# A change to a kernel

A Trainium2 kernel in raw Bass. Each change is traced through the code before it is run; then its result is given, and at the end why.

## The inputs

From the reference program:

~~~python
D_MODEL = 1024
BATCH = 1
SEQ = 512
DEPTH = 2
PLE_DIM = 256
N_EVEN = (DEPTH + 1) // 2
N_ODD = DEPTH // 2
RG_WIDTH = 512
RG_BLOCKS = 8
RG_BLOCK = RG_WIDTH // RG_BLOCKS
RG_CONV = 4
RG_C = 8.0
ML_HEADS = 4
ML_HEAD_DIM = 128
ML_WIDTH = ML_HEADS * ML_HEAD_DIM
ML_CONV = 4
ML_CHUNK = 64
HY_IN = 2 * RG_WIDTH + 4 * ML_WIDTH + 2 * ML_HEADS
HY_MIX = RG_WIDTH + ML_WIDTH
AT_HEADS = 16
AT_KV_HEADS = 4
AT_HEAD_DIM = 64
WINDOW = 128
ROPE_THETA = 10000.0
AT_QKV = (AT_HEADS + 2 * AT_KV_HEADS) * AT_HEAD_DIM
FF_DIM = 3 * D_MODEL
FF_CONV = 3
EPS = 1e-6
N_MIXERS = 4
MACARON_W = 0.5
D_FF = 2816
ROPE_BASE = 10000.0
REL_BUCKETS = 32
REL_MAX_DIST = 128
MLA_HEADS = 16
MLA_Q_RANK = 384
MLA_KV_RANK = 256
MLA_NOPE = 64
MLA_ROPE = 32
MLA_V = 64
MLA_Q_BLOCK = 128
RWKV_HEAD = 64
RWKV_HEADS = D_MODEL // RWKV_HEAD
RWKV_DECAY_LORA = 64
RWKV_A_LORA = 64
RWKV_GATE_LORA = 160
RWKV_GN_EPS = 64e-5
MOBA_HEADS = 16
MOBA_HEAD_DIM = D_MODEL // MOBA_HEADS
MOBA_BLOCK = 256
def setup_inputs(seed=0):
    out = dict(first_inputs(seed))
    for name, value in second_inputs(seed + 1).items():
        if name != "x":
            out[name + "_2"] = value
    return out
def setup_inputs(seed=0):
    import zlib
    import numpy as np
    out = dict(_drawn_inputs(seed))
    spreads = {}
    factors = {'norm_ple': 4.528,
     'rg_b_a': 8.0,
     'rg_b_x': 8.0,
     'ml_conv_b': 6.232,
     'at_q_norm': 8.0,
     'at_k_norm': 8.0,
     'at_sinks': 4.555,
     'ff_conv_b': 3.777,
     'mla_q_norm_2': 8.0,
     'mla_kv_norm_2': 4.984,
     'rwkv_wd1_2': 5.166,
     'rwkv_wd2_2': 4.75,
     'rwkv_a0_2': 4.839,
     'rwkv_gn_w_2': 12.382,
     'rwkv_gn_b_2': 29.003,
     'rwkv_k_k_2': 2.773,
     'rwkv_r_k_2': 3.326}
    for name, (base, spread) in spreads.items():
        noise = np.random.default_rng([zlib.crc32(name.encode()), seed]).standard_normal(out[name].shape)
        drawn = base * np.exp(spread * noise) if base else spread * noise
        out[name] = jnp.asarray(drawn.astype(out[name].dtype))
    for name, factor in factors.items():
        out[name] = (out[name] * factor).astype(out[name].dtype)
    return out
~~~

## The kernel

This version passes the check below. Parts that the changes do not touch are left out, as marked.

~~~python
from contextlib import ExitStack
import numpy as np
import concourse.bass as bass
from concourse import mybir
F32 = mybir.dt.float32
I32 = mybir.dt.int32
ALU = mybir.AluOpType
ACT = mybir.ActivationFunctionType
AX = mybir.AxisListType.X
P = 128
T = 512
NB = T // P
DB = 1024 // P
RING = 3
TILE = 16
GROUPS = 24
# ... lines 17 to 23 left out
def stage(name, products, smalls, blocks):
    STAGES.append((name, products, smalls, blocks))
# ... lines 26 to 36 left out
def ple(n):
    stage(f"norm{n}", 0, 0, 0)
# ... lines 39 to 51 stand in the diff
stage("norm7", 0, 0, 0)
stage("mla_in", 6, 3, 6 * DB)
stage("mla_q", 12, 4, 3 * 16)
# ... lines 55 to 61 stand in the diff
stage("rw_in", 24 + 2 + 16 + 2, 8 + 32 + 8, 24 * DB + 2 * DB + 16 + 2 * DB)
stage("rw", 7 * 16 - 4, 8 * 16 - 4 + 15, 0)
stage("rw_g", 8, 1 + 8, 16)
# ... lines 65 to 68 left out
    at, m, s, w = {}, 0, 0, 0
    for name, products, smalls, blocks in STAGES:
        at[name] = (m, s, w)
# ... lines 72 to 74 left out
AT = starts()
# ... lines 76 to 79 left out
DOWNS = {0: DB, 1: FF1, 3: DB, 4: FF1, 6: FF2, 7: DB, 8: FF2, 9: FF2, 11: FF2}
OUTS = (0, 3, 7)
PARTS = ("P1", "P2", "P6", "P5", "P7", "P4", "P3")
PARTS_TAKEN = ("P6", "P7", "P5", "P4", "P3")
LAST_PARTS = ("P1", "P2", "P6", "P7", "P4", "P5", "P3")
LAST = DB // 2 - 1
# ... lines 86 to 95 left out
def stream():
    tiles, place, skipped, plain = [], {}, 0, None
    for name, _, _, blocks in STAGES:
        w, n = AT[name][2], int("".join(c for c in name if c.isdigit()) or -1)
        if name == f"up{n}" and n in QUARTERED:
            for p in range(QUARTERED[n]):
                of = []
                for b in range(TILE * p, TILE * p + TILE):
# ... lines 104 to 106 left out
                    else:
                        of.append((b - TILE * p, 1, at))
                tiles.append(((name, p), of))
# ... lines 110 to 116 stand in the diff
                        at = w + skipped + (2 * q + e) * ff + k
                        if n in CONVOLVED:
                            at = AT[f"up{n}"][2] + skipped + 48 * (2 * FF1 * DB // 24 + 2 * q + e) + k
# ... lines 120 to 125 stand in the diff
            order = range(blocks)
            if name == "hy_in":
                order = [b for first, n_blocks in HY_PARTS.values() for b in range(first, first + n_blocks)]
# ... lines 129 to 136 left out
            for b in order:
                quarter = b % 8 // 2 if name == "rw_g" and b % 2 else None
# ... lines 139 to 142 left out
                if plain is None or plain == TILE:
                    tiles.append((None, []))
                    plain = 0
# ... lines 146 to 168 left out
def plain_tiles(n):
# ... lines 170 to 176 stand in the diff
        whole = ("P1", "P2") if q == 0 and n in CONVOLVED else ()
        order += [(tiles * q + c, what) for what in whole for c in range(tiles)]
        early = [(c, "P3") for c in range(2)] if whole else []
# ... lines 180 to 184 left out
def up_parts(ff):
    first = [(p, what) for what in ("P1", "P2") for p in range(2)]
    first += [(0, what) for what in ("P3", "P5", "P6", "P7", "P4")] + [(1, what) for what in PARTS[2:]]
    return first + [(p, what) for p in range(2, ff) for what in PARTS]
def sum_buffers():
    place, before, last, turn = {}, {}, {}, 0
# ... lines 191 to 201 left out
        place[name, p], before[name, p] = turn, last.get(turn)
        last[turn], turn = (name, p), 1 - turn
    return place, before
SUM_BUFFER, SUMS_BEFORE = sum_buffers()
# ... lines 206 to 216 left out
def part_order():
    part, taken, copied = {}, {}, {}
    for n, ff in DOWNS.items():
        up, down = f"up{n}", f"down{n}"
        if n in OUTS:
            pass
        elif n in CONVOLVED:
# ... lines 224 to 232 left out
        else:
# ... lines 234 to 242 left out
                copied[up, p, "act"] = len(copied)
# ... lines 244 to 250 stand in the diff
    return part, taken, copied
PART, TAKEN, COPIED = part_order()
def ada_block(g):
    n, first = divmod(g, GROUPS)
# ... lines 255 to 309 left out
def build(nc, io):
    with ExitStack() as ctx:
# ... lines 312 to 314 left out
        def S(name):
            if name not in names:
                names[name] = ctx.enter_context(nc.semaphore(name))
            return names[name]
        X = sb("residual", DB, T)
        H = sb("normed", DB, T)
        A = sb("area_a", 24, T)
        B = sb("area_b", 24, T)
        ring = sb("weight_ring", RING, TILE * P)
        TM = sb("temporary", 4, T)
        SQ = sb("squares", 2, T)
        RB = sb("rstd", T)
        PT = sb("per_layer_input", 2, T)
        D = sb("area_d", 10, T)
# ... lines 329 to 342 left out
        def const(name, j=0, n=P):
            return C[:, CAT[name] + j * n:CAT[name] + (j + 1) * n]
        product_full, small_full = S("product_full"), S("small_full")
# ... lines 346 to 349 left out
        def sbank(s):
            return bank[4 + s % 4]
        def full(eng, m):
            eng.wait_ge(product_full, m + 1)
        def done(eng, m):
            eng.wait_ge(product_done[m % 4], m // 4 + 1)
        def sfull(eng, s):
            eng.wait_ge(small_full, s + 1)
        def sdone(eng, s):
            eng.wait_ge(small_done[s % 4], s // 4 + 1)
        landed = [S(f"tile_landed{j}") for j in range(RING)]
        tile_used = S("tile_used")
        X_T = io["x"]
# ... lines 363 to 369 stand in the diff
            return ple_gate(n, 6) + 2 * at
# ... lines 371 to 375 left out
        ROOT, RSTD = SM[:, 88:92], SM[:, 92:96]
        part_full, part_taken, part_copied = S("part_full"), S("part_taken"), S("part_copied")
        weight_sums = S("weight_sums")
        def part_is_full(eng, name, p, what):
            eng.wait_ge(part_full, PART[name, p, what] + 1)
        def part_is_taken(eng, name, p, what):
            eng.wait_ge(part_taken, TAKEN[name, p, what] + 1)
        def part_is_copied(eng, name, p, what):
            eng.wait_ge(part_copied, COPIED[name, p, what] + 1)
        def tile_landed(eng, n):
            eng.wait_ge(landed[n % RING], 16 * landings(n))
        def tile_weights(n):
            return ring[:, n % RING, :].rearrange("p (b c) -> p b c", c=P)
        def sums_of(name, p):
            place = SUM_BUFFER[name, p]
# ... lines 391 to 395 left out
        HALF = T // 2
# ... lines 397 to 405 left out
        def conv_down_sum(which, i):
            if which == 0:
                return h_halves[:, i, :]
# ... lines 409 to 415 stand in the diff
        def out_source(n, k):
            parts = OUT_SOURCE[n]
            each = DB // len(parts)
            return parts[k // each][:, k % each, :]
# ... lines 420 to 426 left out
        def part_bank(what, beside=False):
# ... lines 428 to 434 stand in the diff
                eng.wait_ge(S("ple_added"), (DB + 2) * (n // 6) + k + 1 + (2 if k >= 6 else 0))
# ... lines 436 to 444 stand in the diff
            name = UPDATE[n]
            if quartered_before(n):
                part_is_taken(eng, name, LAST, ("P2", "P4", "P5", "P3")[at])
# ... lines 448 to 454 stand in the diff
        def ada_weights(g):
# ... lines 456 to 469 left out
        def hy_in(what, j=0):
            return AT["hy_in"][0] + HY_PRODUCTS[what] + j
        HY_SMALL = {}
        for what, heads in (("rg", range(8)), ("columns", (0,)), ("rows", range(8)), ("scores", (0, 1)), ("sums", (0,)),
                            ("scores", (2,)), ("sums", (1,)), ("square", (0,)), ("scores", (3,)), ("sums", (2,)),
                            ("square", (1,)), ("sums", (3,)), ("square", (2, 3))):
# ... lines 476 to 478 left out
        def hy_small(what, hd=0, part=0):
# ... lines 480 to 522 left out
        low_scratch = nc.dram_tensor("low_scratch", (P, 64 * P), F32).ap()
        inverse_scratch = nc.dram_tensor("inverse_scratch", (2, 2, P, 1024), F32).ap()
        def rw_in(what, j=0):
# ... lines 526 to 528 left out
        def mixed_with(what, k):
            place = ("k", "w1", "a1", "g", "v", "r").index(what)
# ... lines 531 to 536 left out
        def by_head(x):
            return x.rearrange("p (e t) -> p e t", t=P)
# ... lines 539 to 545 left out
            (columns_of[:, 32 * n:32 * n + 32].rearrange("p (j c) -> p j c", c=NB) for n in range(5))
        CARRY = SM[:, 0:32].rearrange("p (j c) -> p j c", c=NB)
# ... lines 548 to 555 stand in the diff
        TO_Y = [[H[:, 3 * q + 1 + half, :] for half in range(2)] for q in range(2)]
        flat = D[:, 6:9, :].rearrange("p a t -> p (a t)")
# ... lines 558 to 576 left out
        def _(sp):
# ... lines 578 to 580 left out
            tiles = io["weights"]
            rw_tile = PLACE[AT["rw_in"][2] + RW_PARTS["k"][0]][0]
            def gather_low(g):
# ... lines 584 to 587 left out
                for b in range(4):
                    source = low_scratch[32 * b:32 * b + 32, 16 * g * P:16 * (g + 1) * P]\
                        .rearrange("s (q t) -> q s t", t=P)[:, :, 32 * b:32 * b + 32]
                    first = 32 * b + 16 * (g % 2)
# ... lines 592 to 598 left out
            def load_step(i):
# ... lines 600 to 607 left out
                for n, into in ((0, D32), (1, D32T)):
                    for b in range(4):
# ... lines 610 to 612 left out
                        sp.dma_start(by_head(into[i % 2])[rows, :, rows], source).then_inc(S(f"step_landed{i % 2}"), 16)
# ... lines 614 to 651 left out
        def _(po):
# ... lines 653 to 659 left out
            for h in range(4):
                for j in range(NB):
                    po.wait_ge(S("ml_exp"), 4 * h + j + 1)
                    w = B[:, 12 + 4 * (h % 2) + j, j * P:(j + 1) * P]
                    po.tensor_tensor(w, w, const("upto"), ALU.mult).then_inc(S("ml_masked"), 1)
            def weight_sums_of(n):
                for name, t in QUARTER_NAMES:
# ... lines 667 to 670 left out
                    ni = 4 if name == f"up{n}" else parts[t % len(parts)][1] // 2
# ... lines 672 to 681 left out
                    po.tensor_tensor(s2, s1, w11, ALU.subtract).then_inc(S("pool_sum"), 1)
                    po.tensor_tensor(s3, w11, w21, ALU.subtract).then_inc(S("pool_sum"), 1)
                    po.wait_ge(S("pool_sum"), 3 * g + 3)
# ... lines 685 to 691 stand in the diff
            for k in range(DB):
# ... lines 693 to 698 left out
            for v in range(32):
                lo = 0 if v >= 8 else P
                po.wait_ge(S("at_one_over"), v // 2 + 1)
                for e in range(2):
                    w = at_probs(v)[:, 256 * e + lo:256 * e + 256]
                    one = at_columns("one", v // 2)[:, 2 * (v % 2) + e:2 * (v % 2) + e + 1]
# ... lines 705 to 711 stand in the diff
            x_updated(po, 7, 6)
# ... lines 713 to 717 left out
            for v in range(16 * NB):
                po.wait_ge(S("mla_one_over"), v // 2 + 1)
                w = mla_probs(v)
                one = mla_columns("one", v // 2)[:, v % 2:v % 2 + 1]
# ... lines 722 to 728 stand in the diff
                low, x = small_blocks[h], inverses[h]
                if h == 0:
                    full(po, rw_in("k", 0))
# ... lines 732 to 776 left out
        def _(pe):
            at = {"m": 0, "s": 0, "w": 0, "free_inc": 0, "tiles": []}
            def mm(out, lhsT, rhs, start, stop, inc=None):
                i = pe.matmul(out, lhsT, rhs, start=start, stop=stop)
                if inc is not None:
                    i.then_inc(inc, 1)
                elif at["free_inc"]:
                    i.then_inc(tile_used, at["free_inc"])
                    at["free_inc"] = 0
# ... lines 786 to 796 left out
                if tile not in at["tiles"]:
                    at["tiles"].append(tile)
# ... lines 799 to 801 left out
                stay = [t for t in at["tiles"] if t >= PLACE[w][0]]
# ... lines 803 to 842 left out
            def half_sum(n, half):
                if half == 0:
                    pe.wait_ge(small_done[3], at["s"] // 4)
                    pe.wait_ge(S("half_added"), n)
                    mm(half_bank(n, 0)[:, half0], const("ones"), RB[:, half0], True, False)
                    pe.wait_ge(S("half_squares"), 4 * (n - 1) + 2)
                    slot = x_order(n).index(last_halves(n)[1][0]) % 2
                    mm(half_bank(n, 0)[:, half0], const("ones"), SQ[:, slot, half0], False, True, S("norm_summed"))
                    return
                out = half_bank(n, half)[:, 0:2]
                if n in (3, 7, 10):
                    pe.wait_ge(small_done[2], (at["s"] + 1) // 4)
                else:
                    pe.wait_ge(product_done[free_bank(n)], (at["m"] - free_bank(n) + 3) // 4)
                for x in range(3):
                    if x == 0:
                        pe.wait_ge(S("squares_added"), 5 * (n + 1))
                    else:
                        pe.wait_ge(S("half_squares"), 4 * (n - 1) + 2 * half + x)
                    for e in range(2):
                        t = 2 * half + e
                        source = RB[:, t * P:(t + 1) * P] if x == 0 else SQ[:, x - 1, t * P:(t + 1) * P]
                        last = x == 2 and e == 1
                        mm(out, source, const("pick", t, NB)[:, 2 * half:2 * half + 2], x == 0 and e == 0, last,
                           S("norm_summed") if last else None)
# ... lines 868 to 891 left out
            def project_out(n, rhs):
                w0 = at["w"]
# ... lines 894 to 899 stand in the diff
                    for k in range(DB):
                        if half and j == 6 and k == 4:
                            half_sum(n, 0)
                        mm(pbank(m)[:, cols], kept(w0 + DB * (j - 6) + k), rhs(k)[:, cols], k == 0, k == DB - 1,
                           product_full if k == DB - 1 else None)
                at["w"] = w0 + 2 * DB
# ... lines 906 to 952 left out
            def part(out, left, right, ni, begins, ends, ready=None):
                for i in range(ni):
# ... lines 955 to 961 stand in the diff
                        "P6": lambda i: s[:, 1, i, :], "P7": lambda i: s[:, 2, i, :], "P3": lambda i: s[:, 3, i, :]}
                right = {"P1": lambda i: source(2 * (i0 + i))[:, half0], "P2": lambda i: source(2 * (i0 + i) + 1)[:, half0],
                         "P3": lambda i: source(2 * (i0 + i) + 1)[:, half1],
# ... lines 965 to 970 stand in the diff
                    part_is_copied(pe, name, p, "p1")
                else:
                    part_is_taken(pe, name, p, what)
            def up(n):
# ... lines 975 to 978 left out
                for p, what in up_parts(ff):
# ... lines 980 to 982 left out
                    ready = None
                    if p == 0 and what in ("P1", "P2", "P3"):
                        ready = lambda i: pe.wait_ge(S("normed_ready"),
# ... lines 986 to 988 left out
                    if p == 0 and what in ("P5", "P6", "P7", "P4"):
                        pe.wait_ge(S("token_sums"), at_t + {"P5": 1, "P6": 2, "P7": 3, "P4": 4}[what])
# ... lines 991 to 1009 left out
            def down(n):
# ... lines 1011 to 1017 left out
                for t, what in down_parts(n):
# ... lines 1019 to 1030 left out
                    if q == 0 and conv and what in ("P1", "P2"):
                        ready = lambda i: part_is_taken(pe, f"up{n}", k + 2 * i + (what == "P2"), "MUL")
                    if q == 0 and not conv and what == "P1":
                        ready = lambda i: pe.wait_ge(S("hidden_ready"), at_h + k // 2 + i + 1)
# ... lines 1035 to 1038 left out
                    if t == 0 and conv and what in ("P6", "P7", "P4"):
                        pe.wait_ge(S("conv_hidden_sums"), at_s + {"P6": 2, "P7": 3, "P4": 4}[what])
                    if c == 0:
                        part_is_free(what, *((name, q - 1) if q else (f"up{n}", ff - 1)))
                    sums = conv_down_sum if conv else lambda j, i: down_sums(ff, j)[:, i, :]
# ... lines 1044 to 1049 left out
            def output(n, ready_of):
# ... lines 1051 to 1053 left out
                for q, what in down_parts(n):
# ... lines 1055 to 1059 left out
                    if q == 0 and what in ("P5", "P6", "P7", "P4"):
                        pe.wait_ge(S("out_sums"), sums_before + {"P5": 1, "P6": 2, "P7": 3, "P4": 4}[what])
                    ready = None
                    if q == 0 and what in ("P1", "P2", "P3"):
                        ready = lambda i: ready_of(2 * i + (what != "P1"), int(what == "P3"))
                    if q >= 2 or q == 1 and what not in ("P1", "P2"):
                        part_is_free(what, name, q - 1)
                    elif q == 0:
                        b = PARTS.index(what)
                        if b < 4:
                            pe.wait_ge(product_done[b], (at["m"] - b + 3) // 4)
# ... lines 1071 to 1080 stand in the diff
                ple_ahead(n, 1)
                half_sum(n, 1)
# ... lines 1083 to 1148 left out
            def sums(hd):
                for what in range(2):
                    s = small()
                    for j in range(NB):
                        if what == 0:
                            sdone(pe, hy_small("scores", hd, j))
                            done(pe, hy_in("v", j))
                        mm(sbank(s)[:, j * P:], A[:, 16 + j, hd * P:(hd + 1) * P] if what == 0 else const("ones"),
                           B[:, 12 + 4 * (hd % 2) + j, j * P:], j == 0, j == NB - 1, small_full if j == NB - 1 else None)
# ... lines 1158 to 1461 left out
            def low32(i):
# ... lines 1463 to 1485 stand in the diff
                sdone(pe, RW_SMALL["low64", i])
# ... lines 1487 to 1652 left out
        def _(act):
# ... lines 1654 to 1662 left out
            def stook(i, s):
                i.then_inc(small_done[s % 4], 1)
# ... lines 1665 to 1703 left out
            def norm(n, first=0):
                for i in range(first, 6):
                    square(n, i)
                ready_for(ACT.Sqrt)
                half_square(n, 0)
                half_square(n, 1)
                if n in (2, 5):
                    half_square(n, 2)
                    half_root(n, 0)
                    half_square(n, 3)
                    half_root(n, 1)
                    return
                half_root(n, 0)
                norm_tail(n)
# ... lines 1718 to 1723 left out
            def ada_load(g):
# ... lines 1725 to 1728 left out
                act.dma_start(w[:, 0:k * P], io["weights"][b // TILE][:, b % TILE * P:]).then_inc(ada_landed[g % 2], 16)
# ... lines 1730 to 1734 left out
            def up_gelu(n, layer):
# ... lines 1736 to 1741 left out
                for p in range(FF1):
# ... lines 1743 to 1745 left out
                    a(copy_of("p1", p), part_bank("P1", p == 1), ACT.Identity).then_inc(part_copied, 1)
# ... lines 1747 to 1758 left out
                add_copies(n, lambda q: [ada_load(GROUPS * layer + 18 + 2 * q + e) for e in range(2) if q < 3],
# ... lines 1760 to 1766 stand in the diff
                    part_is_full(act, name, 1 if n in OUTS and q == 0 else tiles * q + tiles - 1, "P1")
                    if q >= 2:
                        part_is_taken(act, name, q - 2, "P6")
                    a(copy_of("p1", q), part_bank("P1", beside), ACT.Identity).then_inc(part_copied, 1)
# ... lines 1771 to 1901 left out
            root(3)
# ... lines 1903 to 1909 stand in the diff
                act.wait_ge(S("angles"), 1)
# ... lines 1911 to 1914 left out
            m0 = AT["at_in"][0]
# ... lines 1916 to 1927 left out
            for w in range(16 + LAG - 1):
# ... lines 1929 to 1931 left out
                for half in range(2):
# ... lines 1933 to 1938 left out
                    if w >= LAG - 1:
# ... lines 1940 to 1944 left out
                        out, turned = (x.rearrange("p (e k) -> p e k", e=2)[:, :, 0 if v >= 8 else P:]
# ... lines 1946 to 1952 stand in the diff
            def up_silu(n):
                name, ff = f"up{n}", QUARTERED[n]
                for p in range(ff):
# ... lines 1956 to 1958 left out
                    a(copy_of("p1", p), part_bank("P1", p == 1), ACT.Identity).then_inc(part_copied, 1)
# ... lines 1960 to 1966 left out
            m0, s0 = AT["mla_in"][:2]
# ... lines 1968 to 1987 left out
            m0 = AT["mla_k"][0]
            for j in range(8):
                full(act, m0 + j)
                a(B[0:64, 2 * j, :], pbank(m0 + j)[0:64, :], ACT.Identity).then_inc(S("mla_even_copied"), 1)
            scale = float(96 ** -0.5)
            for w in range(8 * NB + MLAG - 1):
                for half in range(2):
# ... lines 1995 to 2002 left out
                    if w >= MLAG - 1:
# ... lines 2004 to 2007 left out
                            act.wait_ge(S("mla_summed"), v - 7)
# ... lines 2009 to 2015 stand in the diff
            norm(10, 6)
# ... lines 2017 to 2055 left out
            def copy_low(g, c):
# ... lines 2057 to 2065 left out
                act.dma_start(low_scratch[:, n * T:(n + 1) * T], staging(n)).then_inc(S(f"low_stored{n % 2}"), 16)
# ... lines 2067 to 2151 left out
        def _(dve):
# ... lines 2153 to 2162 left out
            def stook(i, s):
                i.then_inc(small_done[s % 4], 1)
# ... lines 2165 to 2195 left out
            def norm_ended(n):
                half_scaled(n, 0, 4, DB)
                half_rstd(n, 1)
                half_scaled(n, 1, 0, DB)
            def add_square(n, i):
                if 1 <= i < 6:
                    dve.wait_ge(S("square_ready"), square_count(n, i))
                    if i > 1:
                        dve.wait_ge(S("squares_added"), 5 * n + i - 1)
                    tt(RB[:, :], SQ[:, 0, :] if i == 1 else RB[:, :], SQ[:, i % 2, :], ALU.add).then_inc(S("squares_added"), 1)
# ... lines 2206 to 2305 left out
            def add_last(name, n, t, sub, between, rooted, begun):
# ... lines 2307 to 2309 left out
                def add(x, g, part):
                    return tt(x, x, part, ALU.add) if g is None else stt(x, part, g, x, ALU.mult, ALU.add)
# ... lines 2312 to 2315 left out
                add(x11, g1, part_bank("P2")).then_inc(part_taken, 1)
# ... lines 2317 to 2321 left out
                tt(u3, u2, part_bank("P7"), ALU.add).then_inc(part_taken, 1)
# ... lines 2323 to 2325 left out
                add(x21, g2, part_bank("P4")).then_inc(part_taken, 1)
# ... lines 2327 to 2330 left out
                add(x22, g2, part_bank("P5")).then_inc(part_taken, 1)
# ... lines 2332 to 2334 left out
                add(x12, g1, part_bank("P3")).then_inc(part_taken, 1)
            def add_quarters(name, q, t, sub, between):
                p1, u2, u3, u4 = (copy_of(what, q) for what in ("p1", "u2", "u3", "u4"))
                x11, x12, x21, x22 = (X[:, 2 * q + e, half] for e in range(2) for half in (half0, half1))
                g1, g2 = (None if sub is None else MODS[:, 24 * sub + 16 + 2 * q + e, :] for e in range(2))
                def add(x, g, part):
                    return tt(x, x, part, ALU.add) if g is None else stt(x, part, g, x, ALU.mult, ALU.add)
                part_is_copied(dve, name, q, "p1")
                own(add(x11, g1, p1))
                between()
                two = int(name[4:]) in OUTS and q < 2
                part_is_full(dve, name, 1 if two else t, "P2")
                add(x11, g1, part_bank("P2", two and q == 1)).then_inc(part_taken, 1)
                part_is_full(dve, name, t, "P6")
                tt(u2, p1, part_bank("P6"), ALU.add).then_inc(part_taken, 1)
                part_is_taken(dve, name, q, "P6")
                part_is_full(dve, name, t, "P5")
                own(tt(u4, u2, part_bank("P5"), ALU.add))
                own(add(x12, g1, u4))
                part_is_full(dve, name, t, "P7")
                tt(u3, u2, part_bank("P7"), ALU.add).then_inc(part_taken, 1)
                part_is_taken(dve, name, q, "P7")
                own(add(x22, g2, u3))
                add(x22, g2, part_bank("P5")).then_inc(part_taken, 1)
                own(add(x21, g2, u3))
                part_is_full(dve, name, t, "P4")
                add(x21, g2, part_bank("P4")).then_inc(part_taken, 1)
                part_is_full(dve, name, t, "P3")
                add(x12, g1, part_bank("P3")).then_inc(part_taken, 1)
            def add_out(n, sub=None):
                m0 = AT[UPDATE[n]][0]
                def add(m, k, cols):
                    full(dve, m)
                    x, part = X[:, k, cols], pbank(m)[:, cols]
                    if sub is None:
# ... lines 2370 to 2383 stand in the diff
                norm_ended(n)
            def add_quartered(name, sub, also=lambda: None):
                ff = DOWNS[int(name.removeprefix("down"))]
                tiles = len(chunks(ff))
                n = int(name.removeprefix("down")) + 1
                for q in range(DB // 2):
                    t, squares = tiles * q + tiles - 1, lambda: (add_square(n, 2 * q - 2), add_square(n, 2 * q - 1))
                    if q < LAST:
                        add_quarters(name, q, t, sub, squares)
                def begun():
                    half_scaled(n, 0, 0, 4)
                    also()
                add_last(name, n, t, sub, squares, lambda: half_rstd(n, 0), begun)
            def out_sums(n):
                sem, before, parts = S("out_sums"), 4 * OUTS.index(n), OUT_SOURCE[n]
                pairs = DB // 2 // len(parts)
                def each(operands, op):
                    for g, x in enumerate(parts):
                        own_pairs = slice(pairs * g, pairs * g + pairs)
                        b = [x[:, e:2 * pairs:2, half] for e in range(2) for half in (half0, half1)]
                        last = op(b, *(out_sum(n, j)[:, own_pairs, :] for j in operands))
                    last.then_inc(sem, 1)
# ... lines 2406 to 2412 stand in the diff
                for q in range(DB // 2):
# ... lines 2414 to 2584 left out
            branch(2)
            branch(3)
# ... lines 2587 to 2594 stand in the diff
            norm_ended(2)
            def angles():
# ... lines 2597 to 2612 left out
            m0 = AT["at_in"][0]
# ... lines 2614 to 2636 left out
            for w in range(16 + LAG + 1):
# ... lines 2638 to 2661 left out
                if w >= LAG + 1:
                    q = w - LAG - 1
                    n, g = q // 4, q % 4
                    for half in range(2):
# ... lines 2666 to 2668 left out
                        stook(dve.tensor_copy(B[rows, 4 + 2 * g:6 + 2 * g, n * P:(n + 1) * P],
                                              sbank(s)[rows, 0:256].rearrange("p (e t) -> p e t", e=2)), s)
# ... lines 2671 to 2678 stand in the diff
            norm_ended(5)
            mods = MODS[:, :, 0].rearrange("p (s w k) -> p s w k", w=3, k=8)
# ... lines 2681 to 2694 left out
            def up_silu(n):
# ... lines 2696 to 2704 left out
                for p in range(ff):
# ... lines 2706 to 2708 left out
                    tt(z_of(p)[:, half0], p1, part_bank("P2", p == 1), ALU.add).then_inc(part_taken, 1)
# ... lines 2710 to 2717 left out
                    tt(u3, u2, part_bank("P7"), ALU.add).then_inc(part_taken, 1)
                    part_is_taken(dve, name, p, "P7")
                    tt(UPPER[:, half1], u3, part_bank("P5"), ALU.add).then_inc(part_taken, 1)
                    part_is_full(dve, name, p, "P4")
                    tt(UPPER[:, half0], u3, part_bank("P4"), ALU.add).then_inc(part_taken, 1)
                    part_is_full(dve, name, p, "P3")
                    tt(z_of(p)[:, half1], u4, part_bank("P3"), ALU.add).then_inc(part_taken, 1)
# ... lines 2725 to 2727 left out
                tt(down_sums(ff, 2)[:, late:ff // 2, :], A[:, 2 * late + 1:ff:2, half0], down_sums(ff, 1)[:, late:ff // 2, :],
                   ALU.subtract).then_inc(S("hidden_ready"), 1)
# ... lines 2730 to 2768 left out
            m0 = AT["mla_k"][0]
            for j in range(8):
                odd_head(m0 + j, 8 + j + 1, B[0:64, 2 * j + 1, :])
            m0 = AT["mla_v"][0]
# ... lines 2773 to 2780 left out
            for w in range(8 * NB + MLAG + 1):
# ... lines 2782 to 2794 left out
                if w >= MLAG + 1:
                    q = w - MLAG - 1
                    dve.wait_ge(S("mla_summed"), 2 * q + 2)
# ... lines 2798 to 2805 stand in the diff
            up_silu(9)
# ... lines 2807 to 2812 left out
            def first_mix(k, half):
                b, cols, first = A[:, k, :], (half0, half1)[half], HALF if half else 1
# ... lines 2815 to 2908 left out
            def each(m):
                return m.unsqueeze(1).to_broadcast([P, 4, P])
# ... lines 2911 to 2925 stand in the diff
                stook(dve.tensor_copy(by_head(INVERSE_T[i % 2])[0:64, :, 64:128],
# ... lines 2927 to 3039 left out
    hy, at = i["hy_w_in"][0], i["at_w_qkv"][0]
# ... lines 3041 to 3113 left out
def kernel(**inputs):
# ... lines 3115 to 3135 left out
    for name, a in arrays.items():
        dt = I32 if name == "positions" else F32
        io[name] = nc.dram_tensor(f"in_{name}_dram", a.shape, dt, kind="ExternalInput").ap()
    io["out"] = nc.dram_tensor("out_dram", (1024, T), F32, kind="ExternalOutput").ap()
# ... lines 3140 to 3142 left out
~~~

## The check

Each version is built for the chip and then run in the instruction-level simulator with its race detector on. The run must end, and the outputs must be finite and agree with the reference within bounds. A version can fail by a data race, a semaphore race, a deadlock, NaN or inf, wrong values, a read of memory that it has not written, or a refusal by the build. The simulator fills memory that was never written with NaN and refuses most reads of bytes that still belong to an earlier tile.

## Change 1, to the kernel above

~~~diff
--- before.py
+++ after.py
@@ -39,13 +39,13 @@
     stage(f"ple{n}", 2 * DB - AHEAD + 4, 0, DB * (DB + 2))
 stage("norm0", 0, 0, 0)
 stage("hy_in", 12 + 2 + 4 + 4 + 4, 8 + 1 + 8 + 4 * 7, 12 * DB + 8 * DB + 8 + 4 * DB)
-stage("down0", 0, 0, DB * DB)
+stage("down0", 4, 0, DB * DB)
 first_ffn(1)
 ple(2)
 stage("norm3", 0, 0, 0)
 stage("at_in", 10 + 4, 2 * 10, 12 * DB + 2 * DB)
 stage("at", 32, 32 * 2, 0)
-stage("down3", 0, 0, DB * DB)
+stage("down3", 4, 0, DB * DB)
 first_ffn(4)
 ple(5)
 second_ffn(6)
@@ -55,7 +55,7 @@
 stage("mla_k", 8, 0, 16)
 stage("mla_v", 8, 0, 16)
 stage("mla", 0, 0, 0)
-stage("down7", 0, 0, DB * DB)
+stage("down7", 4, 0, DB * DB)
 second_ffn(8)
 second_ffn(9)
 stage("norm10", 0, 0, 0)
@@ -110,7 +110,7 @@
             plain = None
         elif name == f"down{n}" and n in DOWNS:
             ff = DOWNS[n]
-            for q in range(DB // 2):
+            for q in range(LAST if n in OUTS else DB // 2):
                 for c, (k, nk) in enumerate(chunks(ff)):
                     of = []
                     for e in range(2):
@@ -120,6 +120,11 @@
                         of.append((8 * e, nk, at))
                     tiles.append(((name, len(chunks(ff)) * q + c), of))
             plain = None
+            if n in OUTS:
+                plain = TILE
+                for b in range(TILE):
+                    place[w + LAST * TILE + b] = (len(tiles), b)
+                tiles.append((None, [(0, TILE, w + LAST * TILE + skipped)]))
             if n in CONVOLVED:
                 skipped += FFN_BLOCKS
         else:
@@ -170,7 +175,7 @@
     return sum(what is None for what, _ in STREAM[:n + 1])
 def down_parts(n):
     if n in OUTS:
-        return up_parts(LAST) + [(LAST, what) for what in LAST_PARTS]
+        return up_parts(LAST)
     tiles = len(chunks(DOWNS[n]))
     order = []
     for q in range(LAST):
@@ -244,7 +249,7 @@
             taken[up, ff - 1, "MUL"] = len(taken)
         for t, what in down_parts(n):
             part[down, t, what] = len(part)
-        for q in range(DB // 2):
+        for q in range(LAST if n in OUTS else DB // 2):
             for what in LAST_PARTS[1:] if q == LAST else ("P2", *PARTS_TAKEN):
                 taken[down, q, what] = len(taken)
             copied[down, q, "p1"] = len(copied)
@@ -363,7 +368,8 @@
         UPDATE = {1: "down0", 2: "down1", 3: "ple2", 4: "down3", 5: "down4", 6: "ple5", 7: "down6",
                   8: "down7", 9: "down8", 10: "down9", 11: "rw_out", 12: "down11"}
         def update(n, k):
-            return AT[UPDATE[n]][0] + k + (2 if k >= 6 else 0)
+            first = AT[UPDATE[n]][0]
+            return first + k - 4 if UPDATE[n].startswith("down") else first + k + (2 if k >= 6 else 0)
         def ple_gate(n, j):
             return AT[f"ple{n}"][0] + (j if j < AHEAD else 2 * j - AHEAD)
         def ple_half(n, at):
@@ -409,7 +415,8 @@
             if which == 1:
                 return b_halves[:, 28 + i, :]
             return h_halves[:, 12 + i, :] if i < 4 else d_halves[:, i - 4, :]
-        OUT_SUMS = {0: A[:, 16:22, :], 3: B[:, 16:22, :], 7: B[:, 16:22, :]}
+        OUT_NAMES = [f"down{n}" for n in OUTS]
+        OUT_SUMS = {0: A[:, 16:24, :], 3: B[:, 16:24, :], 7: B[:, 16:24, :]}
         OUT_SOURCE = {0: (B[:, 20:24, :], B[:, 0:4, :]), 3: (B[:, 4:12, :],), 7: (H[:, :, :],)}
         def out_sum(n, which):
             return OUT_SUMS[n].rearrange("p a (e t) -> p (a e) t", t=HALF)[:, 4 * which:4 * which + 4, :]
@@ -428,7 +435,9 @@
             return bank[PARTS.index(what)][:, half1 if beside else half0]
         def x_updated(eng, n, k):
             name = UPDATE[n]
-            if name.startswith("down") and int(name[4:]) in DOWNS:
+            if k < 6 and name in OUT_NAMES:
+                part_is_taken(eng, name, k // 2, "P4" if k % 2 else "P3")
+            elif quartered_before(n):
                 later = k // 2 == LAST
                 part_is_taken(eng, name, k // 2, ("P5" if later else "P4") if k % 2 else "P3")
             elif name.startswith("ple"):
@@ -436,9 +445,10 @@
             else:
                 done(eng, update(n, k))
         def quartered_before(n):
-            return n > 0 and UPDATE[n].startswith("down")
+            return n > 0 and UPDATE[n].startswith("down") and UPDATE[n] not in OUT_NAMES
         def x_order(n):
-            return [k ^ 1 if quartered_before(n) else k for k in range(DB)]
+            swapped = DB if quartered_before(n) else 6 if n > 0 and UPDATE[n] in OUT_NAMES else 0
+            return [k ^ 1 if k < swapped else k for k in range(DB)]
         def last_halves(n):
             return [(6, 0), (7, 0), (7, 1), (6, 1)] if quartered_before(n) else [(6, 0), (7, 0), (6, 1), (7, 1)]
         def half_updated(eng, n, at):
@@ -448,7 +458,7 @@
             elif name.startswith("ple"):
                 eng.wait_ge(S("ple_added"), (DB + 2) * (n // 6) + 6 + at + 1)
             else:
-                done(eng, AT[name][0] + 6 + at)
+                done(eng, AT[name][0] + at + (0 if name in OUT_NAMES else 6))
         def square_count(n, i):
             return (DB + 6 * (n - 1) if n else 0) + i + 1
         ada_landed = [S(f"ada_landed{j}") for j in range(2)]
@@ -548,8 +558,7 @@
         D32 = [TM[:, 0, :], TM[:, 2, :]]
         D32T = [TM[:, 1, :], TM[:, 3, :]]
         LOW_T = [D[:, 3, :], D[:, 4, :]]
-        LOW32 = D[:, 2, :]
-        D64 = D[0:64, 5, 0:256].rearrange("p (e t) -> p e t", t=64)
+        LOW32 = D[:, 2, 0:P]
         LOW64 = D[64:128, 5, 0:256].rearrange("p (e t) -> p e t", t=64)
         INVERSE_T = [H[:, 6, :], H[:, 7, :]]
         VALUES_TO_Z = [H[:, 3 * q, :] for q in range(2)]
@@ -685,7 +694,7 @@
                     po.tensor_tensor(s4, w12, s2, ALU.subtract).then_inc(weight_sums, 1)
             sfull(po, hy_small("scores", 3, NB - 1))
             weight_sums_of(0)
-            part_is_full(po, "down0", LAST, "P3")
+            full(po, update(1, DB + 1))
             weight_sums_of(1)
             po.wait_ge(S("ada_summed"), GROUPS)
             po.dma_start(B[:, 2, :].bitcast(I32), io["positions"]).then_inc(S("positions_landed"), 16)
@@ -705,7 +714,7 @@
                     i = po.tensor_tensor(w, w, one.to_broadcast([P, 256 - lo]), ALU.mult)
                 i.then_inc(S("at_probs"), 1)
             weight_sums_of(3)
-            part_is_full(po, "down3", LAST, "P3")
+            part_is_full(po, "down3", LAST - 1, "P3")
             weight_sums_of(4)
             full(po, AT["ple5"][0])
             weight_sums_of(6)
@@ -722,7 +731,7 @@
                 po.tensor_tensor(w, w, one.to_broadcast([P, (v // 2 % NB + 1) * P]), ALU.mult)\
                     .then_inc(S("mla_probs"), 1)
             weight_sums_of(7)
-            part_is_full(po, "down7", LAST, "P4")
+            part_is_full(po, "down7", LAST - 1, "P3")
             weight_sums_of(8)
             weight_sums_of(9)
             def invert(h, steps):
@@ -894,6 +903,8 @@
                 if not PLACE[w0][1]:
                     leave_all()
                 for j, half in last_halves(n):
+                    if UPDATE[n] in OUT_NAMES:
+                        part_is_free(PARTS[at["m"] % 4], UPDATE[n], LAST - 1)
                     m, cols = product(), (half0, half1)[half]
                     if half:
                         leave_for(w0 + DB * (j - 6))
@@ -955,7 +966,7 @@
                     if ready is not None:
                         ready(i)
                     mm(out, left(i), right(i), begins and i == 0, ends and i == ni - 1, part_full if i == ni - 1 else None)
-            def quarter(what, name, p, ni, i0, source, sums, begins, ends, ready=None, beside=False):
+            def quarter(what, name, p, ni, i0, source, sums, begins, ends, ready=None, beside=False, apart=False):
                 w, s = tile_weights(TILE_OF[name, p]), sums_of(name, p)
                 left = {"P1": lambda i: w[:, 2 * i, :], "P2": lambda i: w[:, 2 * i + 1, :],
                         "P4": lambda i: w[:, 9 + 2 * i, :], "P5": lambda i: s[:, 0, i, :],
@@ -965,6 +976,8 @@
                          "P7": lambda i: source(2 * (i0 + i))[:, half1],
                          "P5": lambda i: sums(0, i0 + i), "P6": lambda i: sums(1, i0 + i),
                          "P4": lambda i: sums(2, i0 + i)}
+                if apart:
+                    right["P7"] = lambda i: sums(3, i0 + i)
                 part(part_bank(what, beside), left[what], right[what], ni, begins, ends, ready)
             def part_is_free(what, name, p):
                 if what == "P1":
@@ -1071,10 +1084,9 @@
                         else:
                             pe.wait_ge(small_done[b - 4], (at["s"] - b + 7) // 4)
                     quarter(what, name, q, 4, 0, lambda k: out_source(n, k), lambda j, i: out_sum(n, j)[:, i, :], True, True,
-                            ready, q == 1 and what in ("P1", "P2"))
-                    if q == LAST and what == "P5":
-                        half_sum(n + 1, 0)
-                at["w"] += DB * DB
+                            ready, q == 1 and what in ("P1", "P2"), True)
+                at["w"] += LAST * TILE
+                project_out(n + 1, lambda k: out_source(n, k))
             def ple(n):
                 begin(f"norm{n}")
                 ple_ahead(n, 0)
@@ -1463,23 +1475,27 @@
                 s = small()
                 pe.wait_ge(S(f"step_landed{i % 2}"), 144 * (i // 2 + 1))
                 for e in range(4):
-                    q = slice(e * P, (e + 1) * P)
-                    mm(sbank(s)[:, q], LOW_T[i % 2][:, q], D32[i % 2][:, q], True, True, small_full if e == 3 else None)
+                    for h in (0, 64):
+                        first, o = slice(h, h + 32), e * P + h
+                        mm(sbank(s)[h + 32:h + 64, 32 * e:32 * e + 32], LOW_T[i % 2][first, o + 32:o + 64],
+                           D32[i % 2][first, o:o + 32], True, True, small_full if e == 3 and h else None)
             def inverse32(i):
                 sdone(pe, RW_SMALL["low32", i])
                 s = small()
                 for e in range(4):
-                    mm(sbank(s)[0:64, 64 * e:64 * e + 64], D32T[i % 2][0:64, e * P:e * P + 64], LOW32[0:64, e * P:e * P + 64],
-                       True, True, small_full if e == 3 else None)
+                    mm(sbank(s)[32:64, 32 * e:32 * e + 32], D32T[i % 2][32:64, e * P + 32:e * P + 64],
+                       LOW32[32:64, 32 * e:32 * e + 32], True, True, small_full if e == 3 else None)
                 s = small()
                 for e in range(4):
-                    q = slice(e * P, (e + 1) * P)
-                    mm(sbank(s)[:, q], LOW32[:, q], D32T[i % 2][:, q], True, True, small_full if e == 3 else None)
+                    for h in (0, 64):
+                        second, o = slice(h + 32, h + 64), e * P + h + 32
+                        mm(sbank(s)[h:h + 32, 32 * e:32 * e + 32], LOW32[second, 32 * e:32 * e + 32],
+                           D32T[i % 2][second, o:o + 32], True, True, small_full if e == 3 and h else None)
             def low64(i):
                 s = small()
                 sdone(pe, RW_SMALL["inv32", i])
                 for e in range(4):
-                    mm(sbank(s)[64:128, 64 * e:64 * e + 64], LOW_T[i % 2][0:64, e * P + 64:(e + 1) * P], D64[:, e, :],
+                    mm(sbank(s)[64:128, 64 * e:64 * e + 64], LOW_T[i % 2][0:64, e * P + 64:(e + 1) * P], D32[i % 2][0:64, e * P:e * P + 64],
                        True, True, small_full if e == 3 else None)
             def inverse64(i):
                 s = small()
@@ -1760,7 +1776,7 @@
                            lambda q: ada_copy(BATCHES * layer + 4 + q // 2) if q % 2 else None)
             def add_copies(n, between=None, copied=None):
                 name, tiles = f"down{n}", len(chunks(DOWNS[n]))
-                for q in range(DB // 2):
+                for q in range(LAST if n in OUTS else DB // 2):
                     if between is not None:
                         between(q)
                     beside = n in OUTS and q == 1
@@ -1903,7 +1919,7 @@
             branch_gate(2)
             branch_gate(3)
             add_copies(0)
-            norm(1, 6)
+            norm(1, 4)
             up_gelu(1, 0)
             norm(2, 6)
             def sines():
@@ -1946,7 +1962,7 @@
                                        for x in (B[:, 12 + v % 4, :], sbank(s)[:, :]))
                         stook(a(out, turned, ACT.Identity), s)
             add_copies(3)
-            norm(4, 6)
+            norm(4, 4)
             up_gelu(4, 1)
             norm(5, 6)
             ple(5)
@@ -2009,7 +2025,7 @@
                         a(B[:, 16 + v % 8, 0:(n + 1) * P], mla_turned(v)[:, 0:(n + 1) * P], ACT.Identity)\
                             .then_inc(S("mla_copied"), 1)
             add_copies(7)
-            norm(8, 6)
+            norm(8, 4)
             up_silu(8)
             norm(9, 6)
             up_silu(9)
@@ -2370,14 +2386,21 @@
                         took(tt(x, x, part, ALU.add), m)
                     else:
                         took(stt(x, part, MODS[:, 24 * sub + 16 + k, :], x, ALU.mult, ALU.add), m)
-                for k in range(6):
-                    add(m0 + k, k, slice(0, T))
-                    add_square(n, k - 1)
+                if UPDATE[n] in OUT_NAMES:
+                    m0 -= 6
+                    for q in range(LAST):
+                        add_quarters(UPDATE[n], q, q, sub, lambda: (add_square(n, 2 * q - 2), add_square(n, 2 * q - 1)))
+                else:
+                    for k in range(6):
+                        add(m0 + k, k, slice(0, T))
+                        add_square(n, k - 1)
                 for which, (k, half) in enumerate(last_halves(n)):
                     if which == 3:
                         norm_begun(n)
                     add(m0 + 6 + which, k, (half0, half1)[half])
                     if which == 0:
+                        if UPDATE[n] in OUT_NAMES:
+                            add_square(n, 4)
                         add_square(n, 5)
                     if which == 1:
                         add_half_square(n)
@@ -2406,7 +2429,7 @@
                 each((0,), lambda b, t1: tt(t1, b[1], b[0], ALU.subtract))
                 dve.wait_ge(sem, before + 1)
                 each((0, 1), lambda b, t1, t2: tt(t2, b[3], t1, ALU.subtract))
-                each((), lambda b: tt(b[1], b[3], b[1], ALU.subtract))
+                each((3,), lambda b, t3: tt(t3, b[3], b[1], ALU.subtract))
                 dve.wait_ge(sem, before + 2)
                 each((1, 2), lambda b, t2, t4: tt(t4, b[2], t2, ALU.subtract))
             def add_conv(n, layer):
@@ -2587,8 +2610,7 @@
             dve.wait_ge(S("y_ml"), 4)
             dve.wait_ge(S("y_rg"), 4)
             out_sums(0)
-            add_quartered("down0", None)
-            norm_ended(1)
+            add_out(1)
             up_gelu(1, 0)
             add_conv(1, 0)
             norm_begun(2)
@@ -2671,8 +2693,7 @@
             for v in range(28, 32):
                 sdone(dve, at_small("output", v))
             out_sums(3)
-            add_quartered("down3", None)
-            norm_ended(4)
+            add_out(4)
             up_gelu(4, 1)
             add_conv(4, 1)
             norm_begun(5)
@@ -2798,8 +2819,7 @@
                     dve.tensor_copy(H[:, q // NB, q % NB * P:(q % NB + 1) * P], mla_output(q)).then_inc(S("mla_stored"), 1)
             dve.wait_ge(S("mla_stored"), 8 * NB)
             out_sums(7)
-            add_quartered("down7", 1)
-            norm_ended(8)
+            add_out(8, 1)
             up_silu(8)
             add_quartered("down8", 2)
             norm_ended(9)
@@ -2911,15 +2931,20 @@
             def low32(i):
                 s = RW_SMALL["low32", i]
                 sfull(dve, s)
-                stook(tt(by_head(LOW32), by_head(sbank(s)[:, :]), each(const("level5")), ALU.mult), s)
+                dve.tensor_copy(LOW32[32:64, :], sbank(s)[32:64, 0:P])
+                stook(dve.tensor_copy(LOW32[96:P, :], sbank(s)[96:P, 0:P]), s)
+                dve.tensor_copy(INVERSE_T[i % 2], D32T[i % 2]).then_inc(S("rw_blocks_copied"), 1)
             def inverse32(i):
                 s = RW_SMALL["inv32", i]
                 sfull(dve, s)
-                stook(tt(D64, by_head(D32[i % 2])[0:64, :, 0:64], sbank(s)[0:64, 0:256].rearrange("p (e t) -> p e t", t=64),
-                         ALU.add), s)
+                by_32 = sbank(s)[:, 0:P].rearrange("p (e t) -> p e t", t=32)
+                stook(dve.tensor_copy(by_head(D32[i % 2])[32:64, :, 0:32], by_32[32:64]), s)
                 s = RW_SMALL["inv32_t", i]
                 sfull(dve, s)
-                stook(tt(INVERSE_T[i % 2], D32T[i % 2], sbank(s)[:, :], ALU.add), s)
+                by_32 = sbank(s)[:, 0:P].rearrange("p (e t) -> p e t", t=32)
+                dve.wait_ge(S("rw_blocks_copied"), i + 1)
+                dve.tensor_copy(by_head(INVERSE_T[i % 2])[0:32, :, 32:64], by_32[0:32])
+                stook(dve.tensor_copy(by_head(INVERSE_T[i % 2])[64:96, :, 96:P], by_32[64:96]), s)
             def inverse64(i):
                 s = RW_SMALL["inv64_t", i]
                 sfull(dve, s)
~~~

### Trace

1. The hunks in order, without judgement.
   - `stage("down0"/"down3"/"down7", 4, 0, DB * DB)`: four product numbers each, where there were none.
   - `stream()`: for n in OUTS, three quartered column groups (q = 0..2), then one plain 16-block tile entered in `place`.
   - `down_parts`, `part_order`: the numbers of `part_full`, `part_taken` and `part_copied` drop q = 3 for OUTS.
   - `update`: for names starting with "down" it returns `first + k - 4`.
   - `OUT_SUMS` grows from 6 to 8 rows, as a fourth sum is kept.
   - `x_updated`, `quartered_before`, `x_order`, `half_updated`: OUTS become a mixed case.
   - `D64` goes; `LOW32` shrinks to 128 columns.
   - Pool waits before `weight_sums_of(1)`, `(4)` and `(8)` change.
   - `project_out`, `quarter`, `output`: PE uses `sums(3, ...)` for P7 and ends with four half products in banks 0-3.
   - `low32`, `inverse32` on PE: 32x32 blocks; `low64` reads `D32` in place of `D64`.
   - ACT: `add_copies` runs q < 3, `norm(…, 4)`.
   - DVE: `add_out` handles OUTS; `out_sums` no longer overwrites its source; `low32` and `inverse32` become copies, with a new semaphore `rw_blocks_copied`.

2. Product numbering. `project_out` runs `for j, half in last_halves(n)`. `quartered_before(1)` is now False, so the order is (6,0), (7,0), (6,1), (7,1). That makes four `product()` calls, first to first+3, with first = `AT["down0"][0]`. Each increments `product_full` once, at `k == DB - 1`. The stage's 4 agrees. After down0, `product_full` = first + 4.

3. `update` for down0: k = 6 gives first + 2 and k = 7 gives first + 3, which are the second halves of blocks 6 and 7. `half_updated` uses `AT[name][0] + at + 0`, which is first..first+3. DVE's `add_out` does `m0 -= 6`, then `add(m0 + 6 + which, ...)`, the same four numbers. These agree.

4. Pool wait before `weight_sums_of(1)`: `full(po, update(1, DB + 1))`. DB = 8, so k = 9 and `update` returns first + 9 - 4 = first + 5. `full` is `eng.wait_ge(product_full, m + 1)`, hence `product_full >= first + 6`. By step 2, down0 leaves the count at first + 4. Question: can two more products come before Pool's sums for stage 1 are needed?

5. Who supplies products first+4 and first+5? The next work is `first_ffn(1)`, up1 and down1. Their matmuls go through `quarter` and `part`, whose increment is `part_full if i == ni - 1`, not `product_full`. The stage lines inside `first_ffn` are left out. However, P1, P2, P6 and P5 occupy banks 0-3 through `bank[PARTS.index(what)]`, the four banks that products rotate through, so products there are not to be expected. The next printed products belong to ple2: `ple(n)` begins `begin(f"norm{n}")`, then `ple_ahead(n, 0)`, after the feed-forward stage.

6. Does up1 need Pool past this wait? `quarter` takes `s = sums_of(name, p)` as the stationary operand of P5, P6, P7 and P3. These are the weight sums Pool writes in `weight_sums_of_n` for `name == f"up{n}"`, ending in `.then_inc(weight_sums, 1)`. `weight_sums_of(0)` stands before the wait and `weight_sums_of(1)` after it. PE's wait for them is in left-out lines, but the passing kernel must order that read. So PE stops in up1 for sums that Pool has not begun, while Pool waits for ple2's second product, which PE issues only after down1. The cycle closes. The old wait, `part_is_full(po, "down0", LAST, "P3")`, was met by the end of down0. (Step 6 names the Pool function; its printed name is `weight_sums_of`.)

7. The sibling waits: `part_is_full(po, "down3", LAST - 1, "P3")` and the same for down7. `up_parts(3)` gives (2, "P3") as its last entry, and that number exists. Both can be met.

8. DVE part order: `add_quarters` takes P2, P6, P7, P5, P4, P3, matching ("P2", *PARTS_TAKEN). For q = 0..2, `part_is_copied` needs three ACT copies, and `add_copies` makes three.
   Squares: `between` at q = 1 adds 0 and 1, at q = 2 adds 2 and 3. `add_square(n, 4)` and `add_square(n, 5)` follow at which == 0. ACT's `norm(1, 4)` supplies squares 4 and 5, consistent with the old start of 6 after four groups.

9. PE banks in `project_out`: before each product `part_is_free(PARTS[at["m"] % 4], UPDATE[n], LAST - 1)` waits for the part last in that bank, since PARTS[0..3] are banks 0-3. Closed for bank reuse.

10. The fourth sum: `each((3,), ...)` writes out_sum index 3, half-columns 12 to 15 of 16. Eight rows of 512 give 16 halves, so it fits. P7 previously read the overwritten source at half1 and now reads `sums(3, ...)`. The values are equal.

11. Inversion algebra. `LOW_T[first, o+32:o+64]` against `D32[first, o:o+32]` gives L21·D11 on partitions h+32..h+63. `inverse32` yields D22·L21·D11 at 32:64, copied to `D32[32:64, :, 0:32]`. The transposed product lands at [0:32, 32:64] and [64:96, 96:128] of `INVERSE_T`. The blocks are right.
    Operands start at 0/32/64/96, the positions the Trainium skill's TensorE page lists. In `low32` the two row tiles write quadrants 1 and 3, so no bank × quadrant is shared between row tiles; the PSUM page measures the collision there.

12. Orders in the inversion. `low64` waits for `sdone(... "inv32")`, which follows the DVE write to D32. DVE's read of D32T follows `sfull` of low32, itself after `step_landed`. The wait in `load_step` that must now cover low64's later read of D32 is left out, as is the last reader of `INVERSE_T` two steps back. Both are possible races that cannot be settled, and they lie far later than step 6.

13. Ranking. The certain fault is the Pool wait for `product_full >= first + 6`, when PE reaches only first + 4 before it needs Pool's sums for up1. It holds on every schedule and comes early in the run. The rewritten inversion comes after it. The forecast is that Pool and PE wait on each other and the run never ends. The remaining doubt is whether the left-out feed-forward stage issues any products.

Verdict before the run: it deadlocks (chance of passing: 7 in 100).

### Result

The version deadlocked.

~~~text
DeadlockException: Deadlock detected!
simulate(): machine quiescent with 10 timeline(s) still parked — deadlock:
  Core 0: PE waits for PL, PL waits for PE.
  Core 0: PE is stuck at I-4152 (EventSemaphore, just before kernel.py:789): weight_sums (Sem117) is 3 and must be >= 4. PL I-1247 (TensorTensor, kernel.py:694) would add 1, but comes 4 instructions after I-1241, where PL is stuck; 213 more instructions would add to it.
  Core 0: PL is stuck at I-1241 (EventSemaphore, just before kernel.py:689): product_full (Sem100) is 30 and must be >= 32. PE I-5572 (Matmult, kernel.py:789) would add 1, but comes 1146 instructions after I-4152, where PE is stuck; 291 more instructions would add to it.
  Core 0: SP is stuck at I-110 (DMACopy, kernel.py:653): part_full (Sem114) is 25 and must be >= 30. PE I-4159 (Matmult, kernel.py:789) would add 1, but comes 4 instructions after I-4152, where PE is stuck; 1493 more instructions would add to it.
  Core 0: ACT is stuck at I-16741 (Activation, kernel.py:1672): part_taken (Sem115) is 19 and must be >= 24. DVE I-20265 (TensorTensor, kernel.py:2281) would add 1, but DVE is stuck at it; 1130 more instructions would 
~~~

## Trying a fix

Steps 4 to 6 found this fault. `product_full` is 30 and must be >= 32: first is 26, and down0 adds four. PL waits there through `full(po, update(1, DB + 1))`, before the sums that PE needs, with `weight_sums` at 3 of 4. The ACT line is cut.

~~~diff
--- before.py
+++ after.py
@@ -695,5 +695,5 @@
             sfull(po, hy_small("scores", 3, NB - 1))
             weight_sums_of(0)
-            full(po, update(1, DB + 1))
+            full(po, update(1, DB - 1))
             weight_sums_of(1)
             po.wait_ge(S("ada_summed"), GROUPS)
~~~

`update(1, DB - 1)` is first + 3, so Pool waits for 30, which down0's four products supply before PE needs the sums. That is still the last product of the stage, so every read of `project_out` stays ordered before the sums. The waits for down3 and down7 can be met. The risk is a later fault that the deadlock hid: the load of `D32` against `low64`, or the early copy into `INVERSE_T`. Chance of passing: 77 in 100.

The patched version passed the check.

The patched version passed, so Pool's wait is now met and the run ends; it was not run on a chip. The patch cures the fault and gives up no part of the change: Pool waits for the last product of down0. The pass shows no fault in the load of `D32` or in the early copy into `INVERSE_T`, two risks that the forecast named and that rest on left-out lines.

## Why change 1 failed

The deciding rule comes from the code and the message: a wait must be reachable by increments that do not depend on it. Before the change the down0 stage had no products, and Pool waited there with `part_is_full(po, "down0", LAST, "P3")`, which that stage's own parts met. On a chip the same semaphore cycle would hang; the Trainium skill's page on debugging hangs lists unsatisfiable waits as a usual cause.

The trace in hindsight. The forecast of the trace was right, by the real cause; steps 4 to 6 decided it.

Steps 5 and 6 rested partly on left-out lines, `first_ffn` and PE's wait for the sums; the message shows PE stuck at a wait for `weight_sums`, with its next product 1146 instructions later. Step 12's two possible races were left open on left-out lines; the patched version has the same code there and passes the check, which settles nothing about a chip.

To carry over. When a change renumbers a stage's products, recompute each wait that names them by an offset, and compare its value with the count reached before the waiting engine's own output is needed.
